# One-hot build for the expert-gate matrix shared between the scalar and vector engines, with rounds of two steps and stores moved off the pool queue

A Trainium2 kernel in raw Bass, reviewed for correctness before it was run.

## The reference

~~~python
import jax, jax.numpy as jnp
from jax import lax
import numpy as np
D_MODEL = 1024
BATCH = 1
SEQ = 512
DEPTH = 1
CONV_WIDTH = D_MODEL
CONV_TAPS = 3
POOL_WIDTH = D_MODEL
POOL_WINDOWS = (2, 4, 8, 16)
N_POOL_GROUPS = len(POOL_WINDOWS)
POOL_GROUP = POOL_WIDTH // N_POOL_GROUPS
N_BRANCHES = 2
IN_COLS = 3 * CONV_WIDTH + POOL_WIDTH + N_BRANCHES * D_MODEL
PEER_HEADS = 8
N_KEYS = 128
N_EXPERTS = N_KEYS * N_KEYS
PEER_TOPK = 16
QUERY_DIM = 256
HALF_QUERY = QUERY_DIM // 2
TOKEN_CHUNK = 128
EPS = 1e-6
kernel_name = "hybrid_shortconv_pool_peer_block"
def rmsnorm(x, g):
    xf = x.astype(jnp.float32)
    y = xf * lax.rsqrt(jnp.mean(xf * xf, axis=-1, keepdims=True) + EPS)
    return (y * g.astype(jnp.float32)).astype(x.dtype)
def causal_short_conv(z, w):
    s = z.shape[1]
    zp = jnp.pad(z, ((0, 0), (CONV_TAPS - 1, 0), (0, 0)))
    y = w[0] * zp[:, 0:s]
    for k in range(1, CONV_TAPS):
        y = y + w[k] * zp[:, k:k + s]
    return y
def multiscale_causal_pool(p, w_grp, scale):
    b, s, _ = p.shape
    pf = p.astype(jnp.float32).reshape(b, s, N_POOL_GROUPS, POOL_GROUP)
    cs = jnp.cumsum(pf, axis=1)
    pos = jnp.arange(s)
    outs = []
    for g, win in enumerate(POOL_WINDOWS):
        c = cs[:, :, g]
        lag = jnp.pad(c, ((0, 0), (win, 0), (0, 0)))[:, :s]
        cnt = jnp.minimum(pos + 1, win).astype(jnp.float32)[None, :, None]
        outs.append((c - lag) / cnt - pf[:, :, g])
    pooled = jnp.stack(outs, axis=2).astype(p.dtype)
    mixed = jnp.einsum('bsgc,gcd->bsgd', pooled, w_grp)
    return mixed.reshape(b, s, POOL_WIDTH) * scale
def hybrid_mixer(xn, w_in, conv_w, w_conv_out, pool_w, pool_scale, w_pool_out, w_out):
    proj = xn @ w_in
    c0, c1, c2 = CONV_WIDTH, 2 * CONV_WIDTH, 3 * CONV_WIDTH
    c3 = c2 + POOL_WIDTH
    b_gate = proj[..., :c0]
    c_gate = proj[..., c0:c1]
    h = proj[..., c1:c2]
    p = proj[..., c2:c3]
    g_a = proj[..., c3:c3 + D_MODEL]
    g_b = proj[..., c3 + D_MODEL:]
    y_a = (b_gate * causal_short_conv(c_gate * h, conv_w)) @ w_conv_out
    y_b = multiscale_causal_pool(p, pool_w, pool_scale) @ w_pool_out
    merged = jax.nn.sigmoid(g_a) * y_a + jax.nn.sigmoid(g_b) * y_b
    return merged @ w_out
def peer(xn, w_query, sub_keys, expert_u, expert_v):
    b, s, d = xn.shape
    t = b * s
    xf = xn.reshape(t, d)
    q = (xf @ w_query).reshape(t, PEER_HEADS, 2, HALF_QUERY)
    scores = jnp.einsum('thpk,hpnk->thpn', q, sub_keys).astype(jnp.float32)
    v1, i1 = lax.top_k(scores[:, :, 0], PEER_TOPK)
    v2, i2 = lax.top_k(scores[:, :, 1], PEER_TOPK)
    cand = (v1[..., :, None] + v2[..., None, :]).reshape(t, PEER_HEADS, PEER_TOPK * PEER_TOPK)
    best, pos = lax.top_k(cand, PEER_TOPK)
    e1 = jnp.take_along_axis(i1, pos // PEER_TOPK, axis=-1)
    e2 = jnp.take_along_axis(i2, pos % PEER_TOPK, axis=-1)
    experts = (e1 * N_KEYS + e2).reshape(t, PEER_HEADS * PEER_TOPK)
    gates = jax.nn.softmax(best, axis=-1).reshape(t, PEER_HEADS * PEER_TOPK).astype(xn.dtype)
    def chunk_fn(args):
        xc, ic, gc = args
        u = expert_u[ic]
        a = jax.nn.gelu(jnp.einsum('cd,ced->ce', xc, u), approximate=False) * gc
        v = expert_v[ic]
        return jnp.einsum('ce,ced->cd', a, v)
    n_chunks = t // TOKEN_CHUNK
    out = lax.map(chunk_fn, (xf.reshape(n_chunks, TOKEN_CHUNK, d),
                             experts.reshape(n_chunks, TOKEN_CHUNK, -1),
                             gates.reshape(n_chunks, TOKEN_CHUNK, -1)))
    return out.reshape(b, s, d)
def setup_inputs(seed: int = 0) -> dict:
    key = jax.random.key(seed)
    ks = jax.random.split(key, 18)
    f32 = jnp.float32
    L, D = DEPTH, D_MODEL
    nrm = lambda k, shape, sc: (jax.random.normal(k, shape, f32) * sc)
    return {
        "x": jax.random.normal(ks[0], (BATCH, SEQ, D), f32),
        "norm_mix_g": 1.0 + nrm(ks[1], (L, D), 0.02),
        "w_in": nrm(ks[2], (L, D, IN_COLS), D ** -0.5),
        "conv_w": nrm(ks[3], (L, CONV_TAPS, CONV_WIDTH), CONV_TAPS ** -0.5),
        "w_conv_out": nrm(ks[4], (L, CONV_WIDTH, D), CONV_WIDTH ** -0.5),
        "pool_w": nrm(ks[5], (L, N_POOL_GROUPS, POOL_GROUP, POOL_GROUP), POOL_GROUP ** -0.5),
        "pool_scale": 1.0 + nrm(ks[6], (L, POOL_WIDTH), 0.02),
        "w_pool_out": nrm(ks[7], (L, POOL_WIDTH, D), POOL_WIDTH ** -0.5),
        "w_out": nrm(ks[8], (L, D, D), D ** -0.5),
        "norm_ffn_g": 1.0 + nrm(ks[9], (L, D), 0.02),
        "w_query": nrm(ks[10], (L, D, PEER_HEADS * QUERY_DIM), D ** -0.5),
        "sub_keys": nrm(ks[11], (L, PEER_HEADS, 2, N_KEYS, HALF_QUERY), HALF_QUERY ** -0.5),
        "expert_u": nrm(ks[12], (L, N_EXPERTS, D), D ** -0.5),
        "expert_v": nrm(ks[13], (L, N_EXPERTS, D), 0.5),
        "norm_final_g": 1.0 + nrm(ks[14], (D,), 0.02),
    }
def reference(x, norm_mix_g, w_in, conv_w, w_conv_out, pool_w, pool_scale, w_pool_out,
              w_out, norm_ffn_g, w_query, sub_keys, expert_u, expert_v, norm_final_g):
    h = x
    for l in range(DEPTH):
        xn = rmsnorm(h, norm_mix_g[l])
        h = h + hybrid_mixer(xn, w_in[l], conv_w[l], w_conv_out[l], pool_w[l],
                             pool_scale[l], w_pool_out[l], w_out[l])
        xn = rmsnorm(h, norm_ffn_g[l])
        h = h + peer(xn, w_query[l], sub_keys[l], expert_u[l], expert_v[l])
    return rmsnorm(h, norm_final_g)
_drawn_inputs = setup_inputs
def setup_inputs(seed=0):
    import zlib
    import numpy as np
    out = dict(_drawn_inputs(seed))
    spreads = {}
    factors = {}
    for name, (base, spread) in spreads.items():
        noise = np.random.default_rng([zlib.crc32(name.encode()), seed]).standard_normal(out[name].shape)
        drawn = base * np.exp(spread * noise) if base else spread * noise
        out[name] = __import__('jax').numpy.asarray(drawn.astype(out[name].dtype))
    for name, factor in factors.items():
        out[name] = (out[name] * factor).astype(out[name].dtype)
    return out
~~~

## The kernel before

This version passed the check below.

Parts that the change does not touch are left out, as marked.

~~~python
from contextlib import ExitStack
import numpy as np
import concourse.bass as bass
import concourse.mybir as mybir
F32, F32R, U32 = mybir.dt.float32, mybir.dt.float32r, mybir.dt.uint32
ALU, ACT, AX = mybir.AluOpType, mybir.ActivationFunctionType, mybir.AxisListType
P = 128
T = 512
D = 1024
NB = D // P
TAPS = 3
WINDOWS = (2, 4, 8, 16)
PAD = max(WINDOWS)
HEADS = 8
TOPK = 16
KEYS = 128
HALVES = 2 * HEADS
CHUNKS = T // P
UNITS = CHUNKS * HEADS
EPS = 1e-6
SLOTS = 4
LOWEST = -3.4028234663852886e38
N_IN, N_POOL = 4 * NB, len(WINDOWS)
AT_POOL = N_IN
AT_GATE = AT_POOL + N_POOL
AT_OUT = AT_GATE + 4 * NB
AT_QUERY = AT_OUT + NB
AT_U = AT_QUERY + HALVES
AT_V = AT_U + KEYS
N_TILES = AT_V + KEYS
GT = P
DT = T - GT
DENSE = slice(GT, T)
PAIRS = HEADS * TOPK
ROW_SLOTS = 4
TOPK_STEPS = UNITS // 2 - 3
ONEHOT_AT = TOPK_STEPS + 2
TOKENS_PER_STEP = 64
ONEHOT_STEPS = DT // TOKENS_PER_STEP
PLAIN_AT = ONEHOT_AT + ONEHOT_STEPS
U_STEPS = KEYS // SLOTS
TOKENS_PER_GROUP = 4
GROUPS_PER_STEP = TOKENS_PER_STEP // TOKENS_PER_GROUP
ROWS_ONEHOT = 2 * 8
ROWS_PLAIN = ROWS_ONEHOT + ONEHOT_STEPS * 4
PIECE = 32
N_PIECES = DT // PIECE
USES_GATE = NB
USES_OUT = USES_GATE + NB
USES_QUERY = USES_OUT + NB // SLOTS
USES_U = USES_QUERY + HALVES // SLOTS
USES_V = USES_U + U_STEPS
COL_G_MIX, COL_G_FFN, COL_G_FIN, COL_SCALE, COL_CONV = 0, 8, 16, 24, 32
COL_INV = COL_CONV + TAPS * NB
N_PARAMS = COL_INV + PAD
def ds(i, n=1):
    return bass.ds(i, n)
class MemoryMap:
    def __init__(self, nc, at):
        self.nc, self.at = nc, at
    def __call__(self, name, shape, dtype=F32):
        size = 4 * int(np.prod(shape[1:]))
        tensor = self.nc.alloc_sbuf_tensor_at(name, shape, dtype, offset=self.at)
        self.at += (size + 31) // 32 * 32
        return tensor
class Chain:
    def __init__(self, engine, sem):
        self.engine, self.sem, self.count, self.base = engine, sem, 0, 0
    def enter(self, i, per_pass):
        self.start, self.per_pass, self.count = self.base + self.count, per_pass, 0
        self.base = i * per_pass + self.start
    def leave(self, passes):
        assert self.count == self.per_pass, (self.count, self.per_pass)
        self.base, self.count = self.start + passes * self.per_pass, 0
    def did(self, instruction):
        instruction.then_inc(self.sem, 1)
        self.count += 1
    def wait(self):
        self.engine.wait_ge(self.sem, self.base + self.count)
    def hold(self, carrier):
        self.wait()
        self.engine.sem_inc(carrier, 1)
def build(nc, x_t, params_d, w_in_d, pool_d, gate_d, w_out_d, query_d, keys_d, u_d, v_d, u_rows, out_d,
          act_dram, g_dram):
    ctx = ExitStack()
    with ctx:
# ... lines 87 to 155 left out
        g_sb = g_build("g_sb", [P, 2, KEYS, PIECE])
        assert g_build.at <= peer.at
        v_part = MemoryMap(nc, fixed.at)
        act_in = v_part("act_in", [P, SLOTS, DT])
        g_in = v_part("g_in", [P, N_PIECES, SLOTS, PIECE])
        a_f = v_part("a_f", [P, 2, DT])
        a_hi = v_part("a_hi", [P, SLOTS, DT], F32R)
        a_lo = v_part("a_lo", [P, SLOTS, DT], F32R)
        assert v_part.at <= peer.at
        out_sb = MemoryMap(nc, fixed.at)("out_sb", [P, NB, T])
        bank = [ctx.enter_context(nc.psum_tensor(f"bank{b}", [P, T], F32)) for b in range(8)]
        def sem(name):
            return ctx.enter_context(nc.semaphore(name))
# ... lines 169 to 179 left out
        h_ready = sem("h_ready")
        xn_f = sem("xn_f")
        xn_h = sem("xn_h")
        xn_l = sem("xn_l")
        c_copied, p_copied = sem("c_copied"), sem("p_copied")
        uf_ready, uh_ready, ul_ready = sem("uf_ready"), sem("uh_ready"), sem("ul_ready")
        pf_ready, ph_ready, pl_ready = sem("pf_ready"), sem("ph_ready"), sem("pl_ready")
        mf_ready, mh_ready, ml_ready = sem("mf_ready"), sem("mh_ready"), sem("ml_ready")
        sigmoids = sem("sigmoids")
        gf_ready, gh_ready, gl_ready = sem("gf_ready"), sem("gh_ready"), sem("gl_ready")
        q_ready, scored, scores_ready = sem("q_ready"), sem("scored"), sem("scores_ready")
        act_ready = sem("act_ready")
        act_stored = [sem(f"act_stored{b}") for b in range(SLOTS)]
        shifted, exp_ready, gates_ready = sem("shifted"), sem("exp_ready"), sem("gates_ready")
        turned, turned_copied = sem("turned"), sem("turned_copied")
        onehots_ready, onehots_used = sem("onehots_ready"), sem("onehots_used")
        g_copied = sem("g_copied")
        g_stored = [sem(f"g_stored{k}") for k in range(2)]
        act_loaded = [sem(f"act_loaded{b}") for b in range(SLOTS)]
        g_loaded = sem("g_loaded")
        af_ready, ah_ready, al_ready = sem("af_ready"), sem("ah_ready"), sem("al_ready")
        acc_done = sem("acc_done")
        h2_ready, out_ready, out_stored = sem("h2_ready"), sem("out_ready"), sem("out_stored")
        ident_ready = sem("ident_ready")
        x_turned, x_tok_ready = sem("x_turned"), sem("x_tok_ready")
        rows_loaded = [sem(f"rows_loaded{k}") for k in range(ROW_SLOTS)]
        wait_carried = sem("wait_carried")
        rows_used = sem("rows_used")
        dots_gelu = sem("dots_gelu")
        tok_done = sem("tok_done")
        var_ready, root_ready = sem("var_ready"), sem("root_ready")
# ... lines 211 to 214 left out
        def _(sp):
            def load_raw(source, k, n, slot):
                if not isinstance(n, int) or n >= SLOTS:
                    sp.wait_ge(lo_done, n - SLOTS + 1)
                sp.dma_start(w_raw[:, slot, :], source[ds(k), :, :].rearrange("o p d -> (o p) d")
                             ).then_inc(raw_loaded[slot], 16)
            def load_all(source, first, count, start=0):
                with sp.Fori(start // SLOTS, count // SLOTS) as i:
                    for b in range(SLOTS):
                        load_raw(source, SLOTS * i + b, SLOTS * i + (first + b), b)
            for half in range(2):
                sp.dma_start(h_t[:, 4 * half:4 * half + 4, :], x_t[:, 4 * half:4 * half + 4, :]
# ... lines 227 to 240 left out
            for k in range(2):
                sp.wait_ge(g_stored[k], 16 * N_PIECES // 2)
            def load_v_group(g):
                for b in range(SLOTS):
                    load_raw(v_d, SLOTS * g + b, SLOTS * g + (AT_V + b), b)
                    if not isinstance(g, int):
                        sp.wait_ge(af_ready, SLOTS * g + (b - SLOTS + 1))
                    sp.wait_ge(act_stored[b], 16 * g + 16)
                    sp.dma_start(act_in[:, b, :], act_dram[ds(SLOTS * g + b), :, :].rearrange("o p t -> (o p) t")
                                 ).then_inc(act_loaded[b], 16)
                    if b == 0:
                        if not isinstance(g, int):
                            sp.wait_ge(af_ready, SLOTS * g)
                        sp.dma_start(g_in[:], g_dram[:, :, ds(SLOTS * g, SLOTS), :]).then_inc(g_loaded, 16)
            load_v_group(0)
            with sp.Fori(1, KEYS // SLOTS) as g:
                load_v_group(g)
            for j in range(NB):
# ... lines 259 to 262 left out
        def _(pool):
            pool.memset(ones[:], 1.0).then_inc(consts, 1)
            pool.memset(z_pad[:, 0:TAPS - 1], 0.0).then_inc(consts, 1)
            pool.memset(p_pad[:, 0:PAD], 0.0).then_inc(consts, 1)
            pool.memset(ident[:], 0.0).then_inc(consts, 1)
            pool.iota(iota_rank[:], pattern=[[1, TOPK]], base=0, channel_multiplier=0).then_inc(consts, 1)
            pool.iota(iota_key[:], pattern=[[1, KEYS]], base=0, channel_multiplier=0,
                      allow_small_or_imprecise_dtypes=True).then_inc(consts, 1)
            pool.wait_ge(consts, 6)
            pool.affine_select(out=ident[:], in_=ident[:], compare_op=ALU.not_equal, fill=1.0, base=0,
                               pattern=[[-1, P]], channel_multiplier=1).then_inc(consts, 1)
            def gather(table, r, slot):
                pool.wait_ge(rows_used, r + 1)
                pool.sem_inc(wait_carried, 1)
                pool.indirect_dma_start(out=rows[:, slot, :], out_offset=None,
                                        in_=table.rearrange("a p d -> (a p) d"),
                                        in_offset=bass.IndirectOffsetOnAxis(ap=row_index[:, slot:slot + 1], axis=0)
                                        ).then_inc(rows_loaded[slot], 16)
            def store_activations(step, gathers=0, at=0):
                for b in range(SLOTS):
                    for k in range(gathers * b, gathers * (b + 1)):
                        gather(u_rows, at + k, k % ROW_SLOTS)
                    pool.wait_ge(act_ready, SLOTS * step + (b + 1))
                    pool.dma_start(act_dram[ds(SLOTS * step + b), :, :].rearrange("o p t -> (o p) t"),
                                   act_out[:, b, :]).then_inc(act_stored[b], 16)
            with pool.Fori(0, TOPK_STEPS) as step:
                store_activations(step)
            with pool.Fori(0, 2) as s:
                store_activations(s + TOPK_STEPS, 2, 8 * s)
            with pool.Fori(0, ONEHOT_STEPS) as s:
                store_activations(s + ONEHOT_AT, 1, 4 * s + ROWS_ONEHOT)
                for k in range(2):
                    pool.wait_ge(g_copied, GROUPS_PER_STEP * s + (SLOTS + GROUPS_PER_STEP // 2 * (k + 1)))
                    pool.dma_start(g_dram[:, ds(2 * s + k), :, :].rearrange("p o e t -> p (o e) t"),
                                   g_sb[:, k, :, :]).then_inc(g_stored[k], 16)
            with pool.Fori(0, U_STEPS - PLAIN_AT) as s:
                store_activations(s + PLAIN_AT, 2, 8 * s + ROWS_PLAIN)
            with pool.Fori(0, PAIRS // ROW_SLOTS) as g:
                for slot in range(ROW_SLOTS):
                    gather(v_d, ROW_SLOTS * g + (PAIRS + slot), slot)
        @block.scalar
        def _(act):
            def root(count):
                act.wait_ge(var_ready, count)
                act.activation(scratch[:, 0, :], row_stat[:], ACT.Sqrt).then_inc(root_ready, 1)
            def split_weight(n, slot, times):
                act.wait_ge(raw_loaded[slot], 16 * times)
                if not isinstance(n, int) or n >= SLOTS:
                    act.wait_ge(job_done, n - SLOTS + 1)
                act.activation(w_hi[:, slot, :], w_raw[:, slot, :], ACT.Copy).then_inc(hi_done, 1)
            def norm_hi(base):
                for j in range(NB):
                    act.wait_ge(xn_f, base + j + 1)
                    act.activation(xn_hi[:, j, :], scratch[:, j % 2, :], ACT.Copy).then_inc(xn_h, 1)
            for j in range(NB):
                if j % 4 == 0:
                    act.wait_ge(x_loaded[j // 4], 16)
                if j >= 2:
                    act.wait_ge(summed, j - 1)
                act.activation(scratch[:, j % 2, :], h_t[:, j, :], ACT.Square).then_inc(squared, 1)
            split_weight(0, 0, 1)
            root(1)
# ... lines 325 to 327 left out
            split_weight(3, 3, 1)
            with act.Fori(0, NB) as i:
                act.wait_ge(job_done, SLOTS * i + 1)
                act.activation(p_pad[:, PAD:], bank[0][:], ACT.Copy).then_inc(p_copied, 1)
# ... lines 332 to 335 left out
                act.wait_ge(pf_ready, i + 1)
                act.activation(mix_hi[:, ds(i), :], pool_f[:], ACT.Copy).then_inc(ph_ready, 1)
                split_weight(SLOTS * i + 6, 2, i + 2)
                split_weight(SLOTS * i + 7, 3, i + 2)
                act.wait_ge(uf_ready, i + 1)
                act.activation(u_hi[:, ds(i), :], u_f[:], ACT.Copy).then_inc(uh_ready, 1)
            for g in range(N_POOL):
                act.wait_ge(job_done, AT_POOL + g + 1)
# ... lines 344 to 351 left out
                split_weight(AT_GATE + g, g, NB + 2)
            with act.Fori(0, NB) as i:
                for b, sig in ((0, sig_a), (1, sig_b)):
                    act.wait_ge(job_done, SLOTS * i + (AT_GATE + b + 1))
# ... lines 356 to 359 left out
                act.wait_ge(gf_ready, i + 1)
                act.activation(merged_hi[:, ds(i), :], scratch[:, 0, :], ACT.Copy).then_inc(gh_ready, 1)
            with act.Fori(0, NB // SLOTS) as i:
                for b in range(SLOTS):
                    split_weight(SLOTS * i + (AT_OUT + SLOTS + b), b, i + (2 * NB + 3))
                    act.wait_ge(h_ready, SLOTS * i + (b + 1))
                    act.activation(scratch[:, b % 2, :], h_t[:, ds(SLOTS * i + b), :], ACT.Square).then_inc(squared, 1)
            root(2)
            norm_hi(NB)
            with act.Fori(0, HALVES // SLOTS) as i:
                def copy_scores(b):
                    act.wait_ge(scored, SLOTS * i + (b + 1))
                    act.activation(scores[:, :, ds(SLOTS * i + b), :].rearrange("p c o n -> p c (o n)"),
                                   bank[4 + b][:].rearrange("p (c n) -> p c n", c=CHUNKS),
                                   ACT.Copy).then_inc(scores_ready, 1)
                for b in range(SLOTS):
                    act.wait_ge(job_done, SLOTS * i + (AT_QUERY + b + 1))
                    act.activation(q_sb[:, b, :], bank[b][:], ACT.Copy).then_inc(q_ready, 1)
                    split_weight(SLOTS * i + (AT_QUERY + SLOTS + b), b, i + (AT_QUERY // SLOTS + 2))
                    if b >= 1:
                        copy_scores(b - 1)
                copy_scores(SLOTS - 1)
            for k in range(2):
                act.wait_ge(x_turned, k + 1)
                act.activation(x_tok[:, k * T:(k + 1) * T], bank[4 + k][:], ACT.Copy).then_inc(x_tok_ready, 1)
            def gelu_tile(step, b):
                act.wait_ge(job_done, SLOTS * step + (AT_U + b + 1))
                if not isinstance(step, int) or step > 0:
                    act.wait_ge(act_stored[b], 16 * step)
                act.activation(act_out[:, b, :], bank[b][:, DENSE], ACT.Gelu).then_inc(act_ready, 1)
                split_weight(SLOTS * step + (AT_U + SLOTS + b), b, step + (AT_U // SLOTS + 2))
            def copy_g(s, q):
                if q % 8 == 0 and not isinstance(s, int):
                    act.wait_ge(g_stored[q // 8], 16 * s)
                act.wait_ge(onehots_used, GROUPS_PER_STEP * s + (SLOTS + q + 1))
                t = TOKENS_PER_GROUP * (q % 8)
                act.activation(g_sb[:, q // 8, :, t:t + TOKENS_PER_GROUP].rearrange("p e t -> p t e"),
                               bank[4 + q % SLOTS][:].rearrange("p (t e) -> p t e", e=KEYS),
                               ACT.Copy).then_inc(g_copied, 1)
            def g_step(s):
                for b in range(SLOTS):
                    gelu_tile(s + ONEHOT_AT, b)
                    for q in range(4 * b, 4 * b + 4):
                        copy_g(s, q)
            for b in range(SLOTS):
                gelu_tile(0, b)
            with act.Fori(1, TOPK_STEPS + 1) as step:
                for b in range(SLOTS):
                    gelu_tile(step, b)
            act.wait_ge(shifted, 1)
            act.activation(best[:], best[:], ACT.Exp).then_inc(exp_ready, 1)
            for b in range(SLOTS):
                gelu_tile(TOPK_STEPS + 1, b)
            for k, turned_to in enumerate((e1_t, e2_t, gate_t)):
                act.wait_ge(turned, k + 1)
                act.activation(turned_to[:], bank[4 + k][:, 0:DT], ACT.Copy).then_inc(turned_copied, 1)
            act.sem_inc(g_copied, SLOTS)
            g_step(0)
            with act.Fori(1, ONEHOT_STEPS) as s:
                g_step(s)
            with act.Fori(PLAIN_AT, U_STEPS - 1) as step:
                for b in range(SLOTS):
                    gelu_tile(step, b)
            def split_a(m, b):
                act.wait_ge(af_ready, m + 1)
                act.activation(a_hi[:, b, :], a_f[:, b % 2, :], ACT.Copy).then_inc(ah_ready, 1)
            for b in range(SLOTS):
                gelu_tile(U_STEPS - 1, b)
                split_a(b, b)
            act.wait_ge(rows_used, ROW_SLOTS + PAIRS)
            act.activation(dots[:], dots[:], ACT.Gelu).then_inc(dots_gelu, 1)
            with act.Fori(1, KEYS // SLOTS) as g:
                for b in range(SLOTS):
                    split_weight(SLOTS * g + (AT_V + b), b, g + (AT_V // SLOTS + 1))
                    split_a(SLOTS * g + b, b)
            for j in range(NB):
                act.wait_ge(h2_ready, j + 1)
                if j >= 2:
                    act.wait_ge(summed, NB + 1 + j - 1)
                act.activation(scratch[:, j % 2, :], h_t[:, j, :], ACT.Square).then_inc(squared, 1)
            root(3)
        @block.tensor
        def _(pe):
            def k_block(tensor, slot, k):
                return tensor[:, slot, k * P:(k + 1) * P]
            def tile_product(n, b, uses, act_hi, act_lo, parts=None, base=0, tokens=slice(0, T)):
                pe.wait_ge(lo_done, n + 1)
                pe.wait_ge(bank_free[b], uses)
                for k in range(NB):
                    if parts is not None:
                        pe.wait_ge(parts, base + k + 1)
                    hi, lo = k_block(w_hi, b, k), k_block(w_lo, b, k)
                    out = bank[b][:, tokens]
                    pe.matmul(out, hi, act_hi[:, k, tokens], start=k == 0, stop=False)
                    pe.matmul(out, hi, act_lo[:, k, tokens], start=False, stop=False)
                    last = pe.matmul(out, lo, act_hi[:, k, tokens], start=False, stop=k == NB - 1)
                last.then_inc(job_done, 1)
            pe.wait_ge(consts, 7)
            for j in range(NB):
# ... lines 459 to 465 left out
            for g in range(N_POOL):
# ... lines 467 to 469 left out
                for jo in range(2):
                    to = bank[4 + 2 * (g % 2) + jo]
                    for ki in range(2):
# ... lines 473 to 476 left out
                        last = pe.matmul(to[:], lo, x_hi, start=False, stop=ki == 1)
                last.then_inc(job_done, 1)
            with pe.Fori(0, NB) as i:
                for b, (a_h, a_l) in enumerate(((xn_hi, xn_lo), (xn_hi, xn_lo), (u_hi, u_lo), (mix_hi, mix_lo))):
# ... lines 481 to 488 left out
            pe.wait_ge(h_ready, NB + 1)
            pe.matmul(bank[4][:], ones[:], row_stat[:], start=True, stop=True).then_inc(summed, 1)
            pe.wait_ge(keys_loaded, 16)
            with pe.Fori(0, HALVES // SLOTS) as i:
                def score(b):
                    pe.wait_ge(q_ready, SLOTS * i + (b + 1))
                    for c in range(CHUNKS):
                        last = pe.matmul(bank[4 + b][:, c * KEYS:(c + 1) * KEYS], q_sb[:, b, c * P:(c + 1) * P],
                                         keys_t[:, ds(SLOTS * i + b), :].rearrange("p o n -> p (o n)"),
                                         start=True, stop=True)
                    last.then_inc(scored, 1)
                for b in range(SLOTS):
                    tile_product(SLOTS * i + (AT_QUERY + b), b, i + (USES_QUERY + 1), xn_hi, xn_lo,
                                 xn_l if b == 0 else None, NB)
                    if b >= 1:
                        score(b - 1)
# ... lines 505 to 507 left out
            for k in range(2):
                for j in range(4 * k, 4 * k + 4):
                    at = bank[4 + k][:, (j - 4 * k) * P:(j - 4 * k + 1) * P]
                    pe.matmul(at, xn_hi[:, j, 0:GT], ident_r[:], start=True, stop=False)
                    last = pe.matmul(at, xn_lo[:, j, 0:GT], ident_r[:], start=False, stop=True)
                last.then_inc(x_turned, 1)
            def u_tile(step, b):
                tile_product(SLOTS * step + (AT_U + b), b, step + (USES_U + 1), xn_hi, xn_lo, tokens=DENSE)
            with pe.Fori(0, ONEHOT_AT) as step:
                for b in range(SLOTS):
                    u_tile(step, b)
            pe.wait_ge(x_tok_ready, 2)
            pe.wait_ge(gates_ready, 1)
            for k, tensor in enumerate((e1, e2, best)):
                for c in range(1, CHUNKS):
                    last = pe.transpose(bank[4 + k][:, (c - 1) * P:c * P],
                                        tensor[:, c, :, :].rearrange("p h r -> p (h r)"), ident[:])
                last.then_inc(turned, 1)
            pe.sem_inc(onehots_used, SLOTS)
            with pe.Fori(0, ONEHOT_STEPS) as s:
                for b in range(SLOTS):
                    u_tile(s + ONEHOT_AT, b)
                    for q in range(4 * b, 4 * b + 4):
                        pe.wait_ge(onehots_ready, GROUPS_PER_STEP * s + (q + 1))
                        pe.wait_ge(g_copied, GROUPS_PER_STEP * s + (q + 1))
                        for t in range(TOKENS_PER_GROUP):
                            last = pe.matmul(bank[4 + q % SLOTS][:, t * KEYS:(t + 1) * KEYS],
                                             oh1[:, q % SLOTS, t, :], oh2[:, q % SLOTS, t, :],
                                             start=True, stop=True)
                        last.then_inc(onehots_used, 1)
            with pe.Fori(PLAIN_AT, U_STEPS) as step:
                for b in range(SLOTS):
                    u_tile(step, b)
            def v_tile(g, b, first=False, final=False):
                pe.wait_ge(lo_done, SLOTS * g + (AT_V + b + 1))
                pe.wait_ge(al_ready, SLOTS * g + (b + 1))
                for j in range(NB):
                    if first and j < SLOTS:
                        pe.wait_ge(bank_free[j], USES_V + 1)
                    hi, lo = k_block(w_hi, b, j), k_block(w_lo, b, j)
                    out = bank[j][:, DENSE]
                    pe.matmul(out, hi, a_hi[:, b, :], start=first, stop=False)
                    pe.matmul(out, hi, a_lo[:, b, :], start=False, stop=False)
                    last = pe.matmul(out, lo, a_hi[:, b, :], start=False, stop=final)
                last.then_inc(job_done, 1)
            pe.wait_ge(g_copied, SLOTS + DT // TOKENS_PER_GROUP)
            for b in range(SLOTS):
                v_tile(0, b, first=b == 0)
            with pe.Fori(1, KEYS // SLOTS - 1) as g:
                for b in range(SLOTS):
                    v_tile(g, b)
            for b in range(SLOTS):
                v_tile(KEYS // SLOTS - 1, b, final=b == SLOTS - 1)
            pe.wait_ge(tok_done, 1)
            for j in range(NB):
                pe.transpose(bank[j][:, 0:GT], out_tok[:, j * P:(j + 1) * P], ident[:]).then_inc(acc_done, 1)
            for j in range(NB):
                pe.wait_ge(squared, 2 * NB + j + 1)
                pe.matmul(bank[0][:], ones[:], scratch[:, j % 2, :], start=j == 0, stop=j == NB - 1
                          ).then_inc(summed, 1)
        @block.vector
        def _(dve):
            chain = Chain(dve, dve_step)
            norms = [0]
            def split_weight(n, slot):
                dve.wait_ge(hi_done, n + 1)
                dve.tensor_tensor(w_lo[:, slot, :], w_raw[:, slot, :], w_hi[:, slot, :].bitcast(F32),
# ... lines 575 to 672 left out
            with dve.Fori(0, NB) as i:
# ... lines 674 to 678 left out
                for b, sig in ((2, sig_a), (3, sig_b)):
# ... lines 680 to 683 left out
                    dve.sem_inc(bank_free[b], 1)
                dve.tensor_tensor(scratch[:, 0, :], sig_a[:], sig_b[:], ALU.add).then_inc(gf_ready, 1)
                dve.wait_ge(gh_ready, i + 1)
                dve.tensor_tensor(merged_lo[:, ds(i), :], scratch[:, 0, :], merged_hi[:, ds(i), :].bitcast(F32),
# ... lines 688 to 706 left out
            norm_apply(NB, COL_G_FFN)
            def u_split(step, b):
                dve.wait_ge(act_ready, SLOTS * step + (b + 1))
                dve.sem_inc(bank_free[b], 1)
                split_weight(SLOTS * step + (AT_U + SLOTS + b), b)
# ... lines 712 to 774 left out
            for i, (h, c) in enumerate(((0, 0), (0, 2), (1, 0)), 1):
                dve.wait_ge(scores_ready, SLOTS)
                retrieve(h, c, lambda b: q_split(i, b))
                chain.wait()
            retrieve(1, 2, lambda b: u_split(0, b))
            chain.wait()
            dve.wait_ge(scores_ready, HALVES)
            with dve.Fori(2, HEADS) as h:
                chain.enter(h - 2, 2 * 41)
                for k in range(2):
                    retrieve(h, 2 * k, lambda b: u_split(2 * h + (k - 3), b))
                    chain.wait()
            chain.leave(HEADS - 2)
            flat = lambda tensor: tensor[:, 0, :, :].rearrange("p h r -> p (h r)")
            for k in range(2):
                chain.did(dve.scalar_tensor_tensor(expert[:, k * PAIRS:(k + 1) * PAIRS], flat(e2), float(KEYS),
                                                   flat(e1), ALU.mult, ALU.add))
            chain.wait()
            chain.did(dve.tensor_copy(expert[:, 2 * PAIRS:], expert[:, 0:ROW_SLOTS]))
            chain.did(dve.tensor_copy(row_index[:], expert[:, 0:ROW_SLOTS]))
            chain.wait()
            dve.sem_inc(rows_used, ROW_SLOTS)
            over_ranks = lambda tensor: tensor[:].unsqueeze(3).broadcast_to([P, CHUNKS, HEADS, TOPK])
            chain.did(dve.tensor_copy(denom[:].unsqueeze(3), best[:, :, :, 0:1]))
            chain.wait()
            dve.tensor_tensor(best[:], best[:], over_ranks(denom), ALU.subtract).then_inc(shifted, 1)
            def use_row(r, slot, times, use):
                dve.wait_ge(rows_loaded[slot], 16 * times)
                dve.tensor_copy(row_index[:, slot:slot + 1], expert[:, ds(r + ROW_SLOTS)])
                use(r, slot).then_inc(rows_used, 1)
            def dot(r, slot):
                return dve.scalar_tensor_tensor(rows[:, slot, :], rows[:, slot, :], 1.0, x_tok[:], ALU.mult, ALU.mult,
                                                accum_out=dots[:, ds(r)])
            def u_dots(s, b, per_tile, at):
                for k in range(per_tile * b, per_tile * (b + 1)):
                    use_row(SLOTS * per_tile * s + (at + k), k % ROW_SLOTS,
                            per_tile * s + (at // ROW_SLOTS + k // ROW_SLOTS + 1), dot)
            dve.wait_ge(x_tok_ready, 2)
            for b in range(SLOTS):
                u_split(TOPK_STEPS, b)
                u_dots(0, b, 2, 0)
            dve.wait_ge(exp_ready, 1)
            chain.did(dve.tensor_reduce(denom[:], best[:], AX.X, ALU.add))
            chain.wait()
            chain.did(dve.reciprocal(denom[:], denom[:]))
            chain.wait()
            dve.tensor_tensor(best[:], best[:], over_ranks(denom), ALU.mult).then_inc(gates_ready, 1)
            for b in range(SLOTS):
                u_split(TOPK_STEPS + 1, b)
                u_dots(0, b, 2, 8)
            dve.wait_ge(turned_copied, 3)
            with dve.Fori(0, ONEHOT_STEPS) as s:
                for b in range(SLOTS):
                    for q in range(4 * b, 4 * b + 4):
                        dve.wait_ge(onehots_used, GROUPS_PER_STEP * s + (q + 1))
                        for t in range(TOKENS_PER_GROUP):
                            token = ds(TOKENS_PER_STEP * s + (TOKENS_PER_GROUP * q + t))
                            dve.tensor_scalar(oh1[:, q % SLOTS, t, :], iota_key[:], e1_t[:, token], None,
                                              ALU.is_equal)
                            last = dve.tensor_scalar(oh2[:, q % SLOTS, t, :], iota_key[:], e2_t[:, token],
                                                     gate_t[:, token], ALU.is_equal, ALU.mult)
                        last.then_inc(onehots_ready, 1)
                    u_split(s + ONEHOT_AT, b)
                    u_dots(s, b, 1, ROWS_ONEHOT)
            with dve.Fori(0, U_STEPS - 1 - PLAIN_AT) as s:
                for b in range(SLOTS):
                    u_split(s + PLAIN_AT, b)
                    u_dots(s, b, 2, ROWS_PLAIN)
            def mask(m, g, b):
                dve.wait_ge(act_loaded[b], 16 * g + 16)
                if b == 0:
                    dve.wait_ge(g_loaded, 16 * g + 16)
                if b < 2:
                    if not isinstance(g, int):
                        dve.wait_ge(al_ready, m - 1)
                else:
                    dve.wait_ge(al_ready, m - 1)
                dve.tensor_tensor(a_f[:, b % 2, :].rearrange("p (c t) -> p c t", t=PIECE),
                                  act_in[:, b, :].rearrange("p (c t) -> p c t", t=PIECE),
                                  g_in[:, :, b, :], ALU.mult).then_inc(af_ready, 1)
            def mask_lo(m, b):
                dve.wait_ge(ah_ready, m + 1)
                dve.tensor_tensor(a_lo[:, b, :], a_f[:, b % 2, :], a_hi[:, b, :].bitcast(F32), ALU.subtract
                                  ).then_inc(al_ready, 1)
            for b in range(SLOTS):
                mask(b, 0, b)
                u_split(U_STEPS - 1, b)
                mask_lo(b, b)
                u_dots(0, b, 2, PAIRS - 8)
            def accumulate(r, slot):
                return dve.scalar_tensor_tensor(out_tok[:], rows[:, slot, :], dots[:, ds(r - PAIRS)], out_tok[:],
                                                ALU.mult, ALU.add)
            def v_row(g, b):
                dve.wait_ge(rows_used, ROW_SLOTS * g + (PAIRS + b))
                use_row(ROW_SLOTS * (g - 1) + (PAIRS + b), b, g + PAIRS // ROW_SLOTS, accumulate)
            dve.wait_ge(dots_gelu, 1)
            chain.did(dve.tensor_tensor(dots[:], dots[:], flat(best), ALU.mult))
            chain.did(dve.memset(out_tok[:], 0.0))
            chain.wait()
            with dve.Fori(1, KEYS // SLOTS) as g:
                for b in range(SLOTS):
                    mask(SLOTS * g + b, g, b)
                    split_weight(SLOTS * g + (AT_V + b), b)
                    mask_lo(SLOTS * g + b, b)
                    v_row(g, b)
            for b in range(SLOTS):
                v_row(KEYS // SLOTS, b)
            dve.wait_ge(rows_used, ROW_SLOTS + 2 * PAIRS)
            dve.sem_inc(tok_done, 1)
            for j in range(NB):
# ... lines 885 to 896 left out
def kernel(x, norm_mix_g, w_in, conv_w, w_conv_out, pool_w, pool_scale, w_pool_out, w_out, norm_ffn_g,
           w_query, sub_keys, expert_u, expert_v, norm_final_g):
    import concourse.bacc as bacc
    from concourse.bass_utils import run_bass_kernel_spmd
    a = {k: np.asarray(v) for k, v in locals().items() if k not in ("bacc", "run_bass_kernel_spmd")}
    w = tiles(a["w_in"][0]).reshape(6, NB, P, D)
    by_block = lambda *parts: np.stack(parts, 1).reshape(-1, P, D)
# ... lines 904 to 923 left out
    aps = [nc.dram_tensor(k, v.shape, F32, kind="ExternalInput").ap() for k, v in arrays.items()]
    out = nc.dram_tensor("out", (P, NB, T), F32, kind="ExternalOutput").ap()
    act_dram = nc.dram_tensor("act_dram", (KEYS, P, DT), F32, kind="Internal").ap()
    g_dram = nc.dram_tensor("g_dram", (P, N_PIECES, KEYS, PIECE), F32, kind="Internal").ap()
# ... lines 928 to 931 left out
~~~

## The change

The change takes half of the one-hot work off the vector engine. The scalar engine builds the first one-hot as Relu(1 - |e1 - iota|), while the vector engine keeps the gated second one. The phase is spread over rounds of two expert-u steps, so each 64-token round has eight weight tiles to hide behind. The scalar queue now issues the stores of activations and of the gate matrix, which leaves the pool engine with row gathers only.

~~~diff
--- before.py
+++ after.py
@@ -34,16 +34,18 @@
 PAIRS = HEADS * TOPK
 ROW_SLOTS = 4
 TOPK_STEPS = UNITS // 2 - 3
 ONEHOT_AT = TOPK_STEPS + 2
-TOKENS_PER_STEP = 64
-ONEHOT_STEPS = DT // TOKENS_PER_STEP
-PLAIN_AT = ONEHOT_AT + ONEHOT_STEPS
+ROUND = 2
+TOKENS_PER_ROUND = 64
+ROUNDS = DT // TOKENS_PER_ROUND
+PLAIN_AT = ONEHOT_AT + ROUND * ROUNDS
 U_STEPS = KEYS // SLOTS
 TOKENS_PER_GROUP = 4
-GROUPS_PER_STEP = TOKENS_PER_STEP // TOKENS_PER_GROUP
+GROUPS_PER_ROUND = TOKENS_PER_ROUND // TOKENS_PER_GROUP
 ROWS_ONEHOT = 2 * 8
-ROWS_PLAIN = ROWS_ONEHOT + ONEHOT_STEPS * 4
+ROWS_OF_ROUND = (1, 2) * SLOTS
+ROWS_PLAIN = ROWS_ONEHOT + ROUNDS * sum(ROWS_OF_ROUND)
 PIECE = 32
 N_PIECES = DT // PIECE
 USES_GATE = NB
 USES_OUT = USES_GATE + NB
@@ -191,9 +193,12 @@
         act_ready = sem("act_ready")
         act_stored = [sem(f"act_stored{b}") for b in range(SLOTS)]
         shifted, exp_ready, gates_ready = sem("shifted"), sem("exp_ready"), sem("gates_ready")
         turned, turned_copied = sem("turned"), sem("turned_copied")
-        onehots_ready, onehots_used = sem("onehots_ready"), sem("onehots_used")
+        gaps_ready = sem("gaps_ready")
+        oh1_ready = sem("oh1_ready")
+        oh2_ready = sem("oh2_ready")
+        onehots_used = sem("onehots_used")
         g_copied = sem("g_copied")
         g_stored = [sem(f"g_stored{k}") for k in range(2)]
         act_loaded = [sem(f"act_loaded{b}") for b in range(SLOTS)]
         g_loaded = sem("g_loaded")
@@ -277,30 +282,12 @@
                 pool.indirect_dma_start(out=rows[:, slot, :], out_offset=None,
                                         in_=table.rearrange("a p d -> (a p) d"),
                                         in_offset=bass.IndirectOffsetOnAxis(ap=row_index[:, slot:slot + 1], axis=0)
                                         ).then_inc(rows_loaded[slot], 16)
-            def store_activations(step, gathers=0, at=0):
-                for b in range(SLOTS):
-                    for k in range(gathers * b, gathers * (b + 1)):
-                        gather(u_rows, at + k, k % ROW_SLOTS)
-                    pool.wait_ge(act_ready, SLOTS * step + (b + 1))
-                    pool.dma_start(act_dram[ds(SLOTS * step + b), :, :].rearrange("o p t -> (o p) t"),
-                                   act_out[:, b, :]).then_inc(act_stored[b], 16)
-            with pool.Fori(0, TOPK_STEPS) as step:
-                store_activations(step)
-            with pool.Fori(0, 2) as s:
-                store_activations(s + TOPK_STEPS, 2, 8 * s)
-            with pool.Fori(0, ONEHOT_STEPS) as s:
-                store_activations(s + ONEHOT_AT, 1, 4 * s + ROWS_ONEHOT)
-                for k in range(2):
-                    pool.wait_ge(g_copied, GROUPS_PER_STEP * s + (SLOTS + GROUPS_PER_STEP // 2 * (k + 1)))
-                    pool.dma_start(g_dram[:, ds(2 * s + k), :, :].rearrange("p o e t -> p (o e) t"),
-                                   g_sb[:, k, :, :]).then_inc(g_stored[k], 16)
-            with pool.Fori(0, U_STEPS - PLAIN_AT) as s:
-                store_activations(s + PLAIN_AT, 2, 8 * s + ROWS_PLAIN)
-            with pool.Fori(0, PAIRS // ROW_SLOTS) as g:
-                for slot in range(ROW_SLOTS):
-                    gather(v_d, ROW_SLOTS * g + (PAIRS + slot), slot)
+            for table, at in ((u_rows, 0), (v_d, PAIRS)):
+                with pool.Fori(0, PAIRS // ROW_SLOTS) as g:
+                    for slot in range(ROW_SLOTS):
+                        gather(table, ROW_SLOTS * g + (at + slot), slot)
         @block.scalar
         def _(act):
             def root(count):
                 act.wait_ge(var_ready, count)
@@ -387,21 +374,48 @@
                 if not isinstance(step, int) or step > 0:
                     act.wait_ge(act_stored[b], 16 * step)
                 act.activation(act_out[:, b, :], bank[b][:, DENSE], ACT.Gelu).then_inc(act_ready, 1)
                 split_weight(SLOTS * step + (AT_U + SLOTS + b), b, step + (AT_U // SLOTS + 2))
+                act.wait_ge(act_ready, SLOTS * step + (b + 1))
+                at = act_dram[SLOTS * step + b, :, :] if isinstance(step, int) else \
+                    act_dram[ds(SLOTS * step + b), :, :].rearrange("o p t -> (o p) t")
+                act.dma_start(at, act_out[:, b, :]).then_inc(act_stored[b], 16)
+            key_gap = lambda q: scratch[:, q % 2, :].rearrange("p (t n) -> p t n", n=KEYS)
+            def one_hots(s, q):
+                if q >= GROUPS_PER_ROUND:
+                    s, q = s + 1, q - GROUPS_PER_ROUND
+                group = GROUPS_PER_ROUND * s + q
+                act.wait_ge(onehots_used, group + 1)
+                if not isinstance(group, int) or group >= 2:
+                    act.wait_ge(oh1_ready, group - 1)
+                for t in range(TOKENS_PER_GROUP):
+                    last = act.activation(key_gap(q)[:, t, :], iota_key[:], ACT.Abs, scale=-1.0,
+                                          bias=e1_t[:, ds(TOKENS_PER_GROUP * group + t)])
+                last.then_inc(gaps_ready, 1)
+                act.wait_ge(gaps_ready, group + 1)
+                act.activation(oh1[:, q % SLOTS, :, :], key_gap(q), ACT.Relu, scale=-1.0,
+                               bias=ones[:, 0:1]).then_inc(oh1_ready, 1)
             def copy_g(s, q):
-                if q % 8 == 0 and not isinstance(s, int):
-                    act.wait_ge(g_stored[q // 8], 16 * s)
-                act.wait_ge(onehots_used, GROUPS_PER_STEP * s + (SLOTS + q + 1))
-                t = TOKENS_PER_GROUP * (q % 8)
-                act.activation(g_sb[:, q // 8, :, t:t + TOKENS_PER_GROUP].rearrange("p e t -> p t e"),
+                k, t = q // 8, TOKENS_PER_GROUP * (q % 8)
+                if q % 8 == 0 and (not isinstance(s, int) or s > 0):
+                    act.wait_ge(g_stored[k], 16 * s)
+                act.wait_ge(onehots_used, GROUPS_PER_ROUND * s + (SLOTS + q + 1))
+                act.activation(g_sb[:, k, :, t:t + TOKENS_PER_GROUP].rearrange("p e t -> p t e"),
                                bank[4 + q % SLOTS][:].rearrange("p (t e) -> p t e", e=KEYS),
                                ACT.Copy).then_inc(g_copied, 1)
-            def g_step(s):
-                for b in range(SLOTS):
-                    gelu_tile(s + ONEHOT_AT, b)
-                    for q in range(4 * b, 4 * b + 4):
+            def store_g(s, k):
+                act.wait_ge(g_copied, GROUPS_PER_ROUND * s + (SLOTS + 8 * (k + 1)))
+                act.dma_start(g_dram[:, ds(2 * s + k), :, :].rearrange("p o e t -> p (o e) t"),
+                              g_sb[:, k, :, :]).then_inc(g_stored[k], 16)
+            def g_round(s, last=False):
+                for b in range(ROUND * SLOTS):
+                    gelu_tile(ROUND * s + (ONEHOT_AT + b // SLOTS), b % SLOTS)
+                    for q in (2 * b, 2 * b + 1):
+                        if not last or q + 2 < GROUPS_PER_ROUND:
+                            one_hots(s, q + 2)
                         copy_g(s, q)
+                    if b % SLOTS == SLOTS - 1:
+                        store_g(s, b // SLOTS)
             for b in range(SLOTS):
                 gelu_tile(0, b)
             with act.Fori(1, TOPK_STEPS + 1) as step:
                 for b in range(SLOTS):
@@ -412,12 +426,16 @@
                 gelu_tile(TOPK_STEPS + 1, b)
             for k, turned_to in enumerate((e1_t, e2_t, gate_t)):
                 act.wait_ge(turned, k + 1)
                 act.activation(turned_to[:], bank[4 + k][:, 0:DT], ACT.Copy).then_inc(turned_copied, 1)
+            act.wait_ge(turned_copied, 1)
             act.sem_inc(g_copied, SLOTS)
-            g_step(0)
-            with act.Fori(1, ONEHOT_STEPS) as s:
-                g_step(s)
+            for q in range(2):
+                one_hots(0, q)
+            g_round(0)
+            with act.Fori(1, ROUNDS - 1) as s:
+                g_round(s)
+            g_round(ROUNDS - 1, last=True)
             with act.Fori(PLAIN_AT, U_STEPS - 1) as step:
                 for b in range(SLOTS):
                     gelu_tile(step, b)
             def split_a(m, b):
@@ -523,14 +541,15 @@
                     last = pe.transpose(bank[4 + k][:, (c - 1) * P:c * P],
                                         tensor[:, c, :, :].rearrange("p h r -> p (h r)"), ident[:])
                 last.then_inc(turned, 1)
             pe.sem_inc(onehots_used, SLOTS)
-            with pe.Fori(0, ONEHOT_STEPS) as s:
-                for b in range(SLOTS):
-                    u_tile(s + ONEHOT_AT, b)
-                    for q in range(4 * b, 4 * b + 4):
-                        pe.wait_ge(onehots_ready, GROUPS_PER_STEP * s + (q + 1))
-                        pe.wait_ge(g_copied, GROUPS_PER_STEP * s + (q + 1))
+            with pe.Fori(0, ROUNDS) as s:
+                for b in range(ROUND * SLOTS):
+                    u_tile(ROUND * s + (ONEHOT_AT + b // SLOTS), b % SLOTS)
+                    for q in (2 * b, 2 * b + 1):
+                        pe.wait_ge(oh1_ready, GROUPS_PER_ROUND * s + (q + 1))
+                        pe.wait_ge(oh2_ready, GROUPS_PER_ROUND * s + (q + 1))
+                        pe.wait_ge(g_copied, GROUPS_PER_ROUND * s + (q + 1))
                         for t in range(TOKENS_PER_GROUP):
                             last = pe.matmul(bank[4 + q % SLOTS][:, t * KEYS:(t + 1) * KEYS],
                                              oh1[:, q % SLOTS, t, :], oh2[:, q % SLOTS, t, :],
                                              start=True, stop=True)
@@ -804,43 +823,41 @@
                 use(r, slot).then_inc(rows_used, 1)
             def dot(r, slot):
                 return dve.scalar_tensor_tensor(rows[:, slot, :], rows[:, slot, :], 1.0, x_tok[:], ALU.mult, ALU.mult,
                                                 accum_out=dots[:, ds(r)])
-            def u_dots(s, b, per_tile, at):
-                for k in range(per_tile * b, per_tile * (b + 1)):
-                    use_row(SLOTS * per_tile * s + (at + k), k % ROW_SLOTS,
-                            per_tile * s + (at // ROW_SLOTS + k // ROW_SLOTS + 1), dot)
+            def u_dots(s, per_pass, at, first, count):
+                for k in range(first, first + count):
+                    use_row(per_pass * s + (at + k), k % ROW_SLOTS,
+                            per_pass // ROW_SLOTS * s + (at // ROW_SLOTS + k // ROW_SLOTS + 1), dot)
             dve.wait_ge(x_tok_ready, 2)
             for b in range(SLOTS):
                 u_split(TOPK_STEPS, b)
-                u_dots(0, b, 2, 0)
+                u_dots(0, 8, 0, 2 * b, 2)
             dve.wait_ge(exp_ready, 1)
             chain.did(dve.tensor_reduce(denom[:], best[:], AX.X, ALU.add))
             chain.wait()
             chain.did(dve.reciprocal(denom[:], denom[:]))
             chain.wait()
             dve.tensor_tensor(best[:], best[:], over_ranks(denom), ALU.mult).then_inc(gates_ready, 1)
             for b in range(SLOTS):
                 u_split(TOPK_STEPS + 1, b)
-                u_dots(0, b, 2, 8)
+                u_dots(0, 8, 8, 2 * b, 2)
             dve.wait_ge(turned_copied, 3)
-            with dve.Fori(0, ONEHOT_STEPS) as s:
-                for b in range(SLOTS):
-                    for q in range(4 * b, 4 * b + 4):
-                        dve.wait_ge(onehots_used, GROUPS_PER_STEP * s + (q + 1))
+            with dve.Fori(0, ROUNDS) as s:
+                for b in range(ROUND * SLOTS):
+                    for q in (2 * b, 2 * b + 1):
+                        dve.wait_ge(onehots_used, GROUPS_PER_ROUND * s + (q + 1))
                         for t in range(TOKENS_PER_GROUP):
-                            token = ds(TOKENS_PER_STEP * s + (TOKENS_PER_GROUP * q + t))
-                            dve.tensor_scalar(oh1[:, q % SLOTS, t, :], iota_key[:], e1_t[:, token], None,
-                                              ALU.is_equal)
+                            token = ds(TOKENS_PER_ROUND * s + (TOKENS_PER_GROUP * q + t))
                             last = dve.tensor_scalar(oh2[:, q % SLOTS, t, :], iota_key[:], e2_t[:, token],
                                                      gate_t[:, token], ALU.is_equal, ALU.mult)
-                        last.then_inc(onehots_ready, 1)
-                    u_split(s + ONEHOT_AT, b)
-                    u_dots(s, b, 1, ROWS_ONEHOT)
+                        last.then_inc(oh2_ready, 1)
+                    u_split(ROUND * s + (ONEHOT_AT + b // SLOTS), b % SLOTS)
+                    u_dots(s, sum(ROWS_OF_ROUND), ROWS_ONEHOT, sum(ROWS_OF_ROUND[:b]), ROWS_OF_ROUND[b])
             with dve.Fori(0, U_STEPS - 1 - PLAIN_AT) as s:
                 for b in range(SLOTS):
                     u_split(s + PLAIN_AT, b)
-                    u_dots(s, b, 2, ROWS_PLAIN)
+                    u_dots(s, 8, ROWS_PLAIN, 2 * b, 2)
             def mask(m, g, b):
                 dve.wait_ge(act_loaded[b], 16 * g + 16)
                 if b == 0:
                     dve.wait_ge(g_loaded, 16 * g + 16)
@@ -859,9 +876,9 @@
             for b in range(SLOTS):
                 mask(b, 0, b)
                 u_split(U_STEPS - 1, b)
                 mask_lo(b, b)
-                u_dots(0, b, 2, PAIRS - 8)
+                u_dots(0, 8, PAIRS - 8, 2 * b, 2)
             def accumulate(r, slot):
                 return dve.scalar_tensor_tensor(out_tok[:], rows[:, slot, :], dots[:, ds(r - PAIRS)], out_tok[:],
                                                 ALU.mult, ALU.add)
             def v_row(g, b):
~~~

## The check

The check is the build for the chip, then a run in the instruction-level simulator with its race detector on. The run must end, and the outputs must be finite and agree with the reference within bounds. The ways it can end:

A. it passes
B. a data race: two accesses to the same memory (SBUF, PSUM or DRAM) that nothing orders, a PSUM bank conflict among them
C. a semaphore race: a wait that different increments can meet, or an increment or clear that is not ordered with a wait and can change what the wait sees
D. deadlock or hang: instructions wait on each other for ever, whether the build finds the cycle, the simulator stops, or the run times out
E. NaN or inf turns up in an output or on the way
F. wrong values: finite, but they differ from the reference by more than the check allows
G. a read of memory that was never written or still holds another tile's data, or an access out of bounds
H. the build refuses the kernel: no space, an operand or instruction that the hardware rules do not allow, or a check of the builder such as low-precision accumulation
I. the chip stops the program with an error

## The review, before the run

**oh1 and scratch (new writer: scalar).** `oh1[:, q % SLOTS]` is rewritten after `act.wait_ge(onehots_used, group + 1)`. The count starts at 4, so group G waits for the matmuls of G-4.
- The gap tile `scratch[:, q % 2, :]` holds 4×128 = 512 columns, an exact fit. Relu reads it after `gaps_ready >= group + 1`. Its rewrite two groups later waits for `oh1_ready >= group - 1`, which is that Relu.
- Groups 0 and 1 skip the wait. The earlier norm users of scratch are ordered by vector → `gates_ready` → PE → `turned` → scalar.
- The final norm's Square is ordered because `copy_g` of group 95 waits for a matmul that itself waited for `oh1_ready` 96.
- The same `turned` path orders oh1 against top-k buffers that may share its bytes.

**e1_t.** The scalar engine writes it and then reads it as bias. `act.wait_ge(turned_copied, 1)` covers the first copy, which is e1_t. The vector engine still waits for 3 before it reads e2_t and gate_t.

**PSUM banks 4-7.** `act.sem_inc(g_copied, SLOTS)` may run before the three transpose copies finish. PE also waits for `oh1_ready`, which follows those copies on the scalar engine, and for `oh2_ready`, which follows `turned_copied` 3. Later reuse waits for `g_copied >= G + 1`, the copy of G-4.

**Counts.**
- ROUNDS = 6 and PLAIN_AT = 27. Steps 0, 1-13, 14, 15-26, 27-30 and 31 make 32 on the scalar engine, and PE and vector agree.
- `one_hots` runs 2 + 5×16 + 14 = 96 times. `copy_g` runs 96 times, so PE's final wait of 4 + 96 is met.
- Each `g_stored[k]` gets 6×16 = 96, SP's `16 * N_PIECES // 2`. `store_g` waits for 16s + 12 and 16s + 20, both reached by its own copies.
- Rows: 8 + 8 + 6×12 + 4×8 + 8 = 128. ROWS_PLAIN = 88, and every base and pass size is a multiple of 4, so slot and `times` match r % 4 and r // 4 + 1.

**Deadlock.** In block b the scalar engine needs PE's u tile b, so PE must have finished groups up to 2b-1.
- Their oh1 comes from scalar block b-2, and their oh2 from vector block b-1. The oh2 part of that vector block needs no gelu later than b-2.
- Their banks were freed by scalar blocks up to b-3.
- `one_hots` 2b+2 and 2b+3 need groups 2b-2 and 2b-1, which are done. `copy_g` 2b needs oh1 from block b-1.
- Groups 16 and 17 spill into the next round with the same slot and gap parity, and the last round stops at q+2 < 16. No cycle appears.

**Stores from the scalar queue.** The DMA of act_out waits for `act_ready`. The next Gelu into that slot waits for `act_stored[b] >= 16 * step`, so one store is in flight per semaphore. `g_sb[k]` is refilled after `g_stored[k] >= 16 * s`. SP's waits before reading either DRAM buffer are unchanged. The DMA page allows plain stores from this queue.

**Pool.** Gathers lost their `act_ready` waits, but `rows_used` is first raised after the vector engine has passed step 12's splits, hence act_ready 52. Each reuse of `rows` and `row_index` still waits for `rows_used >= r + 1`.

**Numerics.** Key indices are exact small integers (the old code compared them with is_equal), so Relu(1 - |d|) is exactly 1 or 0. The Trainium skill's "ScalarE: Activation LUTs" lists relu, abs and copy as filler in every table set, so mixing them with Gelu is sound.

**Least trust.** `bias=e1_t[:, ds(TOKENS_PER_GROUP * group + t)]` is a scalar-engine bias at a register-held offset. Elsewhere only vector-engine pointer scalars are shown that way. Next is the hidden memory map: scratch must not share bytes with anything live during the u phase. Its use from the first norm to the last suggests that it lies in the fixed part. Neither gives a concrete fault.

A 86%, B 5%, C 1%, D 2%, E 0.5%, F 2%, G 0.5%, H 2.5%, I 0.5%

Forecast: A.

## The result

The version passed the check.

## An earlier try

An earlier version of this change failed with a data race:

~~~text
RaceCondition: Single-core race (core 0)
READ(e1_t_84) without proper synchronization with prior op WRITE(e1_t_84) which is Activation instruction #418, but this READ is only synchronized with Activation instructions through #415.
Prior Instruction I-1081 : ACT Activation wait:S[turned]>=1 out=[dt.float32@e1_t_84_set:[[384, 128], [1, 384]]] in=[dt.float32@bank4_set:[[512, 128], [1, 384]], 0, 1, 0] func=ActivationFunctionType.Copy  update:S[turned_copied]++1
Current Instruction I-1088 : ACT Activation wait:S[onehots_used]>=1 out=[dt.float32@scratch_55_set:[[1024, 128], [1, 128]]] in=[dt.float32@iota_key_60_set:[[128, 128], [1, 128]], dt.float32@e1_t_84_set:[[384, 128], [1, 1]], -1, 0] func=ActivationFunctionType.Abs 
~~~

From that version to this one:

~~~diff
--- before.py
+++ after.py
@@ -421,18 +421,19 @@
                 for b in range(SLOTS):
                     gelu_tile(step, b)
             act.wait_ge(shifted, 1)
             act.activation(best[:], best[:], ACT.Exp).then_inc(exp_ready, 1)
             for b in range(SLOTS):
                 gelu_tile(TOPK_STEPS + 1, b)
             for k, turned_to in enumerate((e1_t, e2_t, gate_t)):
                 act.wait_ge(turned, k + 1)
                 act.activation(turned_to[:], bank[4 + k][:, 0:DT], ACT.Copy).then_inc(turned_copied, 1)
+            act.wait_ge(turned_copied, 1)
             act.sem_inc(g_copied, SLOTS)
             for q in range(2):
                 one_hots(0, q)
             g_round(0)
             with act.Fori(1, ROUNDS - 1) as s:
                 g_round(s)
             g_round(ROUNDS - 1, last=True)
             with act.Fori(PLAIN_AT, U_STEPS - 1) as step:
                 for b in range(SLOTS):
~~~

## Why

The earlier try decides the riskiest place. The scalar engine writes `e1_t` with the first of the three `turned_to` copies, then reads it as the Abs bias. The try lacked `act.wait_ge(turned_copied, 1)` and stopped with a race between those two instructions: "READ(e1_t_84) without proper synchronization with prior op WRITE(e1_t_84)". Both instructions are marked ACT in the message, so issue order on one engine did not count as an ordering.

The wait that the reading instruction did carry, `onehots_used` at 1, could not help. PE's `pe.sem_inc(onehots_used, SLOTS)` follows the transposes into bank 4, not the scalar copy out of it. The one added line is the whole difference between the two versions, and the race is gone. A count of 1 is enough because the scalar engine reads only `e1_t`, and the first copy raises the semaphore first. The vector engine reads the other two, `e2_t` and `gate_t`, and keeps `dve.wait_ge(turned_copied, 3)`.

By reading, the exposure was probably confined to group 0. Its Relu waits with `act.wait_ge(gaps_ready, group + 1)` on an Abs that stands later than the copies. The message counts synchronization "through #415", so a wait on a later instruction should cover the earlier ones. The race that was reported lies where the pipeline starts.

**The gap tile.** Two other same-engine dependences were guarded from the start. Relu waits for `gaps_ready`, and the Abs that rewrites `scratch[:, q % 2, :]` two groups later waits for `oh1_ready` at `group - 1`, which is the Relu of group - 2. With `group` in place of `group - 1` the wait would ask for the previous group's Relu and only cost overlap. With `group - 2` this wait would no longer ask for the Relu that reads the tile, though by the reasoning above the previous group's `gaps_ready` wait, on an Abs that stands later than that Relu, may still cover it. Neither slip was run.

**oh1 and oh2.** Each has four slots. `onehots_used` starts at 4, so the wait for group + 1 means that the matmuls of group - 4 are done. PE waits for both `oh1_ready` and `oh2_ready`, now that two engines produce its operands.

**Banks 4 to 7.** `act.sem_inc(g_copied, SLOTS)` may open the banks while the second and third transpose copies still run. PE's first write also waits for `oh2_ready`, and the vector engine raises that only after `turned_copied` reached 3.

**Stores on the scalar queue.** A DMA started by the engine that wrote its source still gets a wait: `act.wait_ge(act_ready, SLOTS * step + (b + 1))` for `act_out`, and the `g_copied` wait in `store_g`. Refills wait for `act_stored[b]` and `g_stored[k]`.

**Counts.** There are 6 rounds of 16 groups. `one_hots` runs 2 + 5×16 + 14 = 96 times, and `copy_g` 96 times. Each `g_stored[k]` ends at 96, which is SP's `16 * N_PIECES // 2`. Without the `last` guard two further groups, 96 and 97, would read `e1_t` at columns from 384 on, past its 384; this was not run.

**Numbers.** The old comparison and Relu(1 - |d|) agree for whole-number keys: 1 at d = 0, and 0 from |d| = 1 on.

The evidence does not settle which of the other waits are necessary, since only one was left out in a run. The memory map that places `scratch`, `oh1` and `e1_t` is left out above, so their freedom from overlap rests on the pass. No timing is shown.

## On a chip

The pass does not show that Abs and Relu return exactly 0 and 1 on silicon. The Trainium skill's "ScalarE: Activation LUTs" says that functions come from tables built to an error budget, 1 ULP for relu and abs; an error of that size would leave a tiny change in the gate matrix, but the page calls the budget a stop criterion of the table generator, not a measured error. Whether the new split is faster on a chip rests on nothing shown.

## The review in hindsight

The forecast was right. The deciding step is the `e1_t` paragraph: "The scalar engine writes it and then reads it as bias. `act.wait_ge(turned_copied, 1)` covers the first copy, which is e1_t." That is the very line whose absence made the earlier try race. The count matters too: the review checked that 1 means the `e1_t` copy and that the vector engine still waits for 3.

The paragraph does not say why the line is needed. It could have added that `onehots_used` at 1 is met by PE's priming increment after the transposes, so no other wait before the first Abs covers the copy.

The review gave least trust to the bias at a register-held offset. That built and ran. The start of the one-hot pipeline, where the primed semaphores let the first group through, would have been the better choice, as the earlier try shows.

The tallies of rounds, groups, rows and DMA increments, and the block-by-block search for a cycle, agree with a run that ended and matched the reference.

## What to carry to other kernels

When work moves onto an engine that also produces one of its inputs, look for a semaphore wait between the write and the read. Engine order alone was reported as a race here. Check the first trip by itself: semaphores that are raised in advance let it pass waits that in later trips also carry the missing order. Ask of each wait which instruction's completion raises it, since a signal after a transpose says nothing about the copy that follows.
